# A change to a kernel

A Trainium2 kernel in raw Bass. Each change is traced through the code before it is run; then its result is given, and at the end why.

## The inputs

From the reference program:

~~~python
D_MODEL = 1024
BATCH = 1
SEQ = 512
DEPTH = 1
DEC_BATCH = 1
DEC_SEQ = 32
PAST_LEN = 512
CHUNK = 64
MIX_WIDTH = D_MODEL
WIDTH_A = MIX_WIDTH // 2
WIDTH_B = MIX_WIDTH - WIDTH_A
IN_COLS = 3 * WIDTH_A + 2 * WIDTH_B
CONV_A = 3
CONV_B = 31
N_KEYS = 128
N_EXPERTS = N_KEYS * N_KEYS
PEER_HEADS = 8
PEER_TOPK = 16
D_KEY = 128
PEER_BLOCK = 128
EPS = 1e-6
kernel_name = 'hymba_style_conv_hybrid_peer_stream_step'
_drawn_inputs = setup_inputs
def setup_inputs(seed: int = 0) -> dict:
    key = jax.random.key(seed)
    ks = jax.random.split(key, 20)
    f32 = jnp.float32
    def nrm(k, shape, scale):
        return jax.random.normal(k, shape, f32) * scale
    def gain(k, shape):
        return 1.0 + 0.05 * jax.random.normal(k, shape, f32)
    return {
        'x_prompt': nrm(ks[0], (BATCH, SEQ, D_MODEL), 1.0),
        'x_sample': nrm(ks[1], (DEC_BATCH, DEC_SEQ, D_MODEL), 1.0),
        'cache_conv_a': nrm(ks[2], (DEPTH, DEC_BATCH, CONV_A - 1, WIDTH_A), 1.0),
        'cache_conv_b': nrm(ks[3], (DEPTH, DEC_BATCH, CONV_B - 1, WIDTH_B), 1.0),
        'norm_mix_g': gain(ks[4], (DEPTH, D_MODEL)),
        'w_in': nrm(ks[5], (DEPTH, D_MODEL, IN_COLS), D_MODEL ** -0.5),
        'conv_a_w': nrm(ks[6], (DEPTH, CONV_A, WIDTH_A), CONV_A ** -0.5),
        'conv_b_w': nrm(ks[7], (DEPTH, CONV_B, WIDTH_B), CONV_B ** -0.5),
        'conv_b_b': nrm(ks[8], (DEPTH, WIDTH_B), 0.02),
        'conv_norm_g': gain(ks[9], (DEPTH, WIDTH_B)),
        'conv_norm_b': nrm(ks[10], (DEPTH, WIDTH_B), 0.02),
        'out_norm_a_g': gain(ks[11], (DEPTH, WIDTH_A)),
        'out_norm_b_g': gain(ks[12], (DEPTH, WIDTH_B)),
        'w_out': nrm(ks[13], (DEPTH, MIX_WIDTH, D_MODEL), MIX_WIDTH ** -0.5),
        'norm_ffn_g': gain(ks[14], (DEPTH, D_MODEL)),
        'w_q': nrm(ks[15], (DEPTH, D_MODEL, PEER_HEADS * 2 * D_KEY), D_MODEL ** -0.5),
        'sub_keys': nrm(ks[16], (DEPTH, PEER_HEADS, 2, N_KEYS, D_KEY), D_KEY ** -0.5),
        'u_experts': nrm(ks[17], (DEPTH, N_EXPERTS, D_MODEL), D_MODEL ** -0.5),
        'v_experts': nrm(ks[18], (DEPTH, N_EXPERTS, D_MODEL), PEER_HEADS ** -0.5),
        'final_norm_g': gain(ks[19], (D_MODEL,)),
    }
def setup_inputs(seed=0):
    import zlib
    import numpy as np
    out = dict(_drawn_inputs(seed))
    spreads = {}
    factors = {'conv_norm_b': 3.316}
    for name, (base, spread) in spreads.items():
        noise = np.random.default_rng([zlib.crc32(name.encode()), seed]).standard_normal(out[name].shape)
        drawn = base * np.exp(spread * noise) if base else spread * noise
        out[name] = __import__('jax').numpy.asarray(drawn.astype(out[name].dtype))
    for name, factor in factors.items():
        out[name] = (out[name] * factor).astype(out[name].dtype)
    return out
~~~

## The kernel

This version passes the check below. Parts that the changes do not touch are left out, as marked.

~~~python
from contextlib import ExitStack
import concourse.bass as bass
from concourse import mybir
F32 = mybir.dt.float32
F32R = mybir.dt.float32r
U32 = mybir.dt.uint32
I32 = mybir.dt.int32
F16 = mybir.dt.float16
ALU = mybir.AluOpType
ACT = mybir.ActivationFunctionType
AX_X = mybir.AxisListType.X
P = 128
D = 1024
KC = D // P
T_PROMPT, T_SAMPLE = 512, 32
T = T_PROMPT + T_SAMPLE
HALF = T // 2
WIDTH = 512
WC = WIDTH // P
TAPS_A, TAPS_B = 3, 31
HIST_A, HIST_B = TAPS_A - 1, TAPS_B - 1
PAD_A = 2 * HIST_A + T
PAD_B = 2 * HIST_B + T
HEADS, TOPK, NKEYS = 8, 16, 128
TILES = T // P
EPS = 1e-6
HALF_D = D // 2
SQ_X = KC
# ... lines 29 to 33 left out
N_IN, N_OUT, N_Q = 5 * WC, KC, 2 * HEADS
# ... lines 35 to 40 left out
GATE_PIECES = 3
OUTPUTS = 2 * KC
FIRST_OUT = N_IN
# ... lines 44 to 50 left out
TILE_AT = tuple(t * P for t in range(TILES))
DTILES = TILES - 1
PACKED = GATHERED - P
PACKED_AT = T - PACKED
PARTS = P // PACKED
PACKED_HEADS = HEADS // PARTS
GT = 32
GTS = DENSE // GT
BATCH = 4
# ... lines 60 to 101 left out
N_CACHE = CACHE_A + WC * 2 * HIST_B
def build(nc, stream, x_t, params, sub_keys, u_rows, v_rows, final_g, y_dense, y_rows, caches):
    gates_dram = nc.dram_tensor("gates_dram", (GTS, P, NKEYS, GT), F32, kind="Internal").ap()
    acts_dram = nc.dram_tensor("acts_dram", (N_U // QUARTER, P, QUARTER * DENSE), F32, kind="Internal").ap()
    with ExitStack() as ctx:
        def sb_in(stack, name, shape, dt=F32):
            return stack.enter_context(nc.sbuf_tensor(name, shape, dt))
        def sb(name, shape, dt=F32):
            return sb_in(ctx, name, shape, dt)
        def sem(name):
            return ctx.enter_context(nc.semaphore(name))
        par = sb("par", [P, N_PARAMS])
        hid = sb("hid", [P, KC, T])
        moving = ExitStack()
        mov_hi = sb_in(moving, "mov_hi", [P, KC, T], F32R)
        mov_lo = sb_in(moving, "mov_lo", [P, KC, T], F32R)
# ... lines 118 to 122 left out
        sq_f = sb("sq_f", [P, DTILES, D])
        gain_rows = sb("gain_rows", [P, D])
        y_rows_sb = sb("y_rows_sb", [P, D])
        moving_rest = sb("moving_rest", [P, 2 * KC * T - 2 * KC * DENSE - 2 * D])
        raw = sb("raw", [P, RING, KC * P])
        w_hi = sb("w_hi", [P, RING, KC * P], F32R)
        w_lo = sb("w_lo", [P, RING, KC * P], F32R)
        ones = sb("ones", [P, P])
        eps = sb("eps", [P, 1])
        iota_i = sb("iota_i", [P, P], I32)
        ident = sb("ident", [P, P])
        ident_half = sb("ident_half", [P, P], F16)
        twice_iota = sb("twice_iota", [P, P, 2], F16)
        products = ExitStack()
        prod = sb_in(products, "prod", [P, 2, DENSE])
        products.close()
        first_scores = ExitStack()
        scores_g0 = sb_in(first_scores, "scores_g0", [P, HEADS // 2, 2 * NKEYS])
        first_scores.close()
# ... lines 142 to 147 stand in the diff
        pad_b = sb_in(mixer, "pad_b", [P, WC, PAD_B])
        conv = sb_in(mixer, "conv", [P, PAD_B])
        nrm = sb_in(mixer, "nrm", [P, KC, T])
        sq = sb_in(mixer, "sq", [P, KC, T])
        mixer.close()
        queries = ExitStack()
        q_ring = sb_in(queries, "q_ring", [P, RING, T])
        queries.close()
        act_ring = sb("act_ring", [P, RING, DENSE])
        sums_x = sb("sums_x", [P, D])
        gate = sb("gate", [P, GATE_ROWS, TOPK])
# ... lines 159 to 161 left out
        sums = sb("sums", [P, D])
# ... lines 163 to 211 left out
        ps_misc = ctx.enter_context(nc.psum_tensor("ps_misc", [P, 4, 512], F32))
# ... lines 213 to 216 left out
        hi_made = sem("hi_made")
        lo_made = sem("lo_made")
        low_made = sem("low_made")
        unit_done = sem("unit_done")
        act_took = sem("act_took")
        dve_took = sem("dve_took")
        consts_made = sem("consts_made")
        iota_made = sem("iota_made")
        ident_made = sem("ident_made")
        sq_made = sem("sq_made")
        out_half_done = sem("out_half_done")
        late_out_done = sem("late_out_done")
        hid_made = sem("hid_made")
        sum_done = sem("sum_done")
# ... lines 231 to 236 stand in the diff
        mov_hi_made = sem("mov_hi_made")
        mov_lo_made = sem("mov_lo_made")
        low_odd_made = sem("low_odd_made")
        in_scaled = sem("in_scaled")
        sigmoid_made = sem("sigmoid_made")
        pool_step = sem("pool_step")
        pad_a_made = sem("pad_a_made")
        taps_made = sem("taps_made")
        pads_ready = sem("pads_ready")
        conv_b_made = sem("conv_b_made")
        ya_made = sem("ya_made")
        centred = sem("centred")
        scaled_b = sem("scaled_b")
        silu_made = sem("silu_made")
        cache_made = sem("cache_made")
        cache_saved = sem("cache_saved")
# ... lines 253 to 296 left out
        def par_col(name, i, n=1):
            return par[:, PARAMS[name] + i:PARAMS[name] + i + n]
        def halves(ap):
            return ap.rearrange("p (a b) -> p a b", a=2)
        def half(ap, a):
            return ap[:, a * HALF:(a + 1) * HALF]
# ... lines 303 to 306 left out
        rank = ps_misc[:, 3, 64:64 + 2 * DTILES * TOPK].bitcast(U32).rearrange("p (s t k) -> p s t k", s=2, k=TOPK)
        place = ps_misc[:, 3, 192:192 + TOPK]
        def by_slot(n, a, b):
            bank = ps_misc[:, 2 + n // 2].bitcast(F16)
            return bank[:, 512 * (n % 2) + a:512 * (n % 2) + b]
        def value_banks(t):
            return ps_misc[:, 2 * t:2 * t + 2, :] if t < DTILES - 1 else ps_unit[:, 0:2, :]
        def value_row(t):
            return value_banks(t).rearrange("p b n -> p (b n)")
        def wait_split(engine, lap, j, by_dve):
            if by_dve:
                engine.wait_ge(low_made, RING * (lap - LOW_LAP) + j + 1)
            else:
                engine.wait_ge(hi_made, RING * lap + j + 1)
                engine.wait_ge(lo_made, RING * lap + j + 1)
        def unit_psum(j):
            return ps_unit[:, 2 * (j % 2):2 * (j % 2) + 2, 0:HALF]
        def sum_psum(pair_of_banks):
            return ps_misc[:, 2 * pair_of_banks:2 * pair_of_banks + 2, 0:HALF]
# ... lines 326 to 334 stand in the diff
                if not (isinstance(lap, int) and lap == 0):
                    wait_split(sp, lap - 1, j, by_dve)
                src = stream[bass.ds(RING * lap + j, 1)].rearrange("a p n -> p (a n)")
                sp.dma_start(raw[:, j, :], src).then_inc(raw_in[j], 16)
            def load_acts(quarter, s):
                for n in range(2):
                    sp.wait_ge(act_saved[n], 16 * (quarter + 1))
                acts = acts_dram[bass.ds(quarter, 1)].rearrange("a p t -> p (a t)")
                sp.dma_start(acts_in[:, s].rearrange("p a n -> p (a n)"), acts).then_inc(acts_back[s], 16)
            def load_gates(group, s, piece):
                part = slice(piece * GTS // GATE_PIECES, (piece + 1) * GTS // GATE_PIECES)
                g = gates_dram[part, :, bass.ds(GROUP * group, GROUP), :].rearrange("g p e t -> p g (e t)")
                sp.dma_start(gates_in[s][:, part].rearrange("p g e t -> p g (e t)"), g).then_inc(gates_back[s], 16)
            def load_x(k):
                sp.dma_start(hid[:, k], x_t[:, k]).then_inc(x_in[k], 16)
# ... lines 350 to 373 left out
            sp.wait_ge(act_took, N_IN + N_Q + N_U)
# ... lines 375 to 407 left out
            sp.wait_ge(cache_saved, 16)
        @block.gpsimd
        def _(pool):
            nc.gpsimd.memset(ones[:], 1.0).then_inc(consts_made, 1)
            nc.gpsimd.memset(eps[:], EPS).then_inc(consts_made, 1)
            nc.gpsimd.iota(iota_i[:], [[1, P]], base=0, channel_multiplier=0).then_inc(iota_made, 1)
            nc.gpsimd.memset(ident[:], 0.0).then_inc(ident_made, 1)
            pool.wait_ge(ident_made, 1)
            nc.gpsimd.affine_select(out=ident[:], in_=ident[:], compare_op=ALU.not_equal, fill=1.0, base=0,
                                    pattern=[[-1, P]], channel_multiplier=1).then_inc(ident_made, 1)
            def split_low(lap, j):
                pool.wait_ge(raw_in[j], 16 * (lap + 1))
                pool.wait_ge(hi_made, RING * lap + j + 1)
                if not (isinstance(lap, int) and lap == 0):
                    pool.wait_ge(unit_done, RING * (lap - 1) + j + 1)
                nc.gpsimd.tensor_tensor(w_lo[:, j, :], raw[:, j, :], w_hi[:, j, :].bitcast(F32),
                                        ALU.subtract).then_inc(lo_made, 1)
            steps = [0]
            def step(ins):
                ins.then_inc(pool_step, 1)
                steps[0] += 1
                pool.wait_ge(pool_step, steps[0])
            def times(out, a, b):
                return nc.gpsimd.tensor_tensor(out, a, b, ALU.mult)
# ... lines 432 to 436 left out
            for u in range(N_IN):
                if u == 0:
                    split_low(0, 2)
                    split_low(0, 3)
                    pool.wait_ge(rstd_made, 1)
                elif 1 < u < N_IN - 1:
                    split_low((u + 2) // RING, (u + 2) % RING)
                if u == 2:
                    step(times(rstd_2, rstd[:], rstd[:]))
                c, part = (u - 2 * WC) // 3, (u - 2 * WC) % 3
                pool.wait_ge(act_took, u + 1)
                if u == 0:
                    continue
                if u < 2 * WC:
                    times(proj[:, u], proj[:, u], rstd[:]).then_inc(in_scaled, 1)
                    continue
                h, cc, b = (proj[:, 2 * WC + 3 * c + n] for n in range(3))
                if part == 1:
                    step(times(h, h, rstd_2))
                    pool.wait_ge(pads_ready, 1)
                    times(pad_a[:, c, HIST_A:HIST_A + T_PROMPT], h[:, 0:T_PROMPT], cc[:, 0:T_PROMPT])
# ... lines 458 to 463 stand in the diff
                    plus(taps[0], taps[0], taps[1]).then_inc(pool_step, 1)
                    steps[0] += 2
                    pool.wait_ge(pool_step, steps[0])
                    plus(h[:, 0:T_PROMPT], taps[0][:, 0:T_PROMPT], taps[2][:, 0:T_PROMPT])
                    step(plus(h[:, T_PROMPT:T], taps[0][:, HIST_A + T_PROMPT:], taps[2][:, HIST_A + T_PROMPT:]))
                    times(h, h, b).then_inc(ya_made, 1)
            def fetch(n):
                table, s = (u_rows, n) if n < SLOTS else (v_rows, value_slot(n - SLOTS))
                if n == 0:
                    pool.wait_ge(rows_turned, 2)
# ... lines 474 to 482 left out
            for u in range(N_IN + 1, FIRST_U):
# ... lines 484 to 486 left out
                if u == FIRST_Q + 2:
                    for a in range(2):
                        if a == 1:
                            split_low(u // RING, u % RING)
                        for k in range(1, KC, 2):
                            pool.wait_ge(mov_hi_made, (2 + a) * KC + k + 1)
# ... lines 493 to 498 left out
                if u == FIRST_OUT + RING:
                    for c in range(1, WC):
                        pool.wait_ge(sq_made, SQ_X + 2 * WC + c + 1)
                        ins = plus(sq[:, 0], sq[:, 0], sq[:, c])
                        if c < WC - 1:
                            step(ins)
                    ins.then_inc(silu_added, 1)
# ... lines 506 to 513 left out
        def _(pe):
            def unit(lap, j, hi, lo, chunk_ready=None):
                u = RING * lap + j
                pe.wait_ge(hi_made, u + 1)
                pe.wait_ge(lo_made, u + 1)
# ... lines 519 to 527 left out
                last.then_inc(unit_done, 1)
            def channel_sum(src, ks, chunks, to, n_sq=None):
                for k in ks:
                    if n_sq is not None:
                        pe.wait_ge(sq_made, n_sq + k + 1)
                    for a in range(2):
                        last = nc.tensor.matmul(sum_psum(to)[:, a, :], ones[:], src(k)[:, a * HALF:(a + 1) * HALF],
                                                start=(k == 0), stop=(k == chunks - 1))
                    if k == chunks - 1:
                        last.then_inc(sum_done, 1)
            def total(squares, n, last_made, to, halves_of=(0, 1)):
# ... lines 539 to 546 left out
                last.then_inc(sum_done, 1)
            def first_unit():
                pe.wait_ge(hi_made, 1)
# ... lines 550 to 555 left out
                pe.wait_ge(lo_made, 1)
# ... lines 557 to 560 left out
                last.then_inc(unit_done, 1)
            def squares_ready(k):
                for at, n, made, src in ((2, KC, sq_made, sq[:, KC - 1]), (KC - 3, 1, sq_added, sq[:, 0])):
                    if k == at:
                        pe.wait_ge(made, n)
                        for a in range(2):
                            last = nc.tensor.matmul(sum_psum(0)[:, a, :], ones[:], half(src, a),
                                                    start=(k == 2), stop=(k != 2))
                        if k != 2:
                            last.then_inc(sum_done, 1)
            pe.wait_ge(consts_made, 2)
            first_unit()
            for j in range(1, RING):
                if j >= 2:
                    pe.wait_ge(act_took, j - 1)
                unit(0, j, mov_hi, mov_lo, squares_ready if j == 1 else None)
            with pe.Fori(1, N_IN // RING) as lap:
                for j in range(RING):
                    pe.wait_ge(act_took, RING * lap + j - 1)
                    unit(lap, j, mov_hi, mov_lo)
            def out_unit(group, n):
                j = n % RING
                ready = KC + group * WC if n == 0 else None
                u = FIRST_OUT + group * WC + n
                pe.wait_ge(hi_made, u + 1)
# ... lines 586 to 594 stand in the diff
                        if ready and o == 0:
                            pe.wait_ge(mov_hi_made, ready + k + 1)
                            pe.wait_ge(mov_lo_made, ready + k + 1)
                        for m, (w, mov) in enumerate(((w_hi, mov_hi), (w_hi, mov_lo), (w_lo, mov_hi))):
                            for a in range(2):
                                at = (WC * o + k) * P
                                last = nc.tensor.matmul(out[:, a, :], w[:, j, at:at + P],
# ... lines 602 to 621 stand in the diff
            pe.wait_ge(lo_made, FIRST_Q)
            for a in range(2):
                for o in range(2):
                    if a == 0:
                        pe.wait_ge(dve_took, OUTPUTS - 3 + o)
                    for k in range(WC):
                        for m, (w, mov) in enumerate(((w_hi, mov_hi), (w_hi, mov_lo), (w_lo, mov_hi))):
                            at = (WC * o + k) * P
                            last = nc.tensor.matmul(unit_psum(o)[:, a, :], w[:, RING - 1, at:at + P],
                                                    half(mov[:, WC + k], a),
                                                    start=(k == 0 and m == 0), stop=(k == WC - 1 and m == 2))
                    last.then_inc(unit_done if a and o else late_out_done, 1)
            total(sq, 2, (sq_made, SQ_H + KC), 0, (0,))
            total(sq, 3, (sq_made, SQ_H + KC + 2), 0, (1,))
            pe.wait_ge(dve_took, OUTPUTS)
            def first_queries():
                for a in range(2):
                    for j in range(2):
                        if a == 0:
                            pe.wait_ge(hi_made, FIRST_Q + j + 1)
                            pe.wait_ge(lo_made, FIRST_Q + j + 1)
                        for k in range(KC):
                            if j == 0:
                                pe.wait_ge(mov_hi_made, (2 + a) * KC + k + 1)
                                if k % 2:
                                    pe.wait_ge(low_odd_made, (a * KC + k) // 2 + 1)
                                else:
                                    pe.wait_ge(mov_lo_made, 2 * KC + (a * KC + k) // 2 + 1)
# ... lines 650 to 653 left out
                        if a == 1:
                            last.then_inc(unit_done, 1)
            def head_scores(head, s):
                pe.wait_ge(act_took, N_IN + 2 * head + 2)
                if not (isinstance(head, int) and head == 0):
                    pe.wait_ge(scores_took, head)
                for side in range(2):
# ... lines 661 to 664 left out
                    part, at = (head % PARTS) * PACKED, (head // PARTS) * 2 * NKEYS + side * NKEYS
# ... lines 666 to 670 left out
            pe.wait_ge(ident_made, 2)
# ... lines 672 to 727 left out
            def turn(n):
                for t in range(DTILES):
                    src = (ij, gate_parts)[n // 2][:, n % 2, t].rearrange("p h k -> p (h k)")
# ... lines 731 to 807 left out
        def _(act):
            def split_high(lap, j):
                lap, j = lap + j // RING, j % RING
                act.wait_ge(raw_in[j], 16 * (lap + 1))
                if not (isinstance(lap, int) and lap == 0):
                    act.wait_ge(unit_done, RING * (lap - 1) + j + 1)
                nc.scalar.activation(w_hi[:, j, :], raw[:, j, :], ACT.Copy).then_inc(hi_made, 1)
            def take(lap, j, out, func=ACT.Copy):
                act.wait_ge(unit_done, RING * lap + j + 1)
                nc.scalar.activation(halves(out), unit_psum(j % RING), func).then_inc(act_took, 1)
            def root(n, to, scale):
                act.wait_ge(sum_done, n)
                nc.scalar.activation(halves(std[:]), sum_psum(to), ACT.Sqrt, bias=eps[:], scale=scale).then_inc(std_made, 1)
# ... lines 821 to 824 left out
            for k in range(KC):
# ... lines 826 to 828 left out
                nc.scalar.activation(mov_hi[:, k], hid[:, k], ACT.Copy,
                                     scale=par_col("mix_g", k)).then_inc(mov_hi_made, 1)
            split_high(0, 1)
            for k in range(KC):
                nc.scalar.activation(sq[:, k], hid[:, k], ACT.Square).then_inc(sq_made, 1)
# ... lines 834 to 837 left out
            def gates_of(c):
                act.wait_ge(in_scaled, 2 * c + 1)
                nc.scalar.activation(proj[:, 2 * c + 1], proj[:, 2 * c + 1], ACT.Sigmoid).then_inc(sigmoid_made, 1)
            def taps_of(c):
                act.wait_ge(pad_a_made, c + 1)
                for k in range(TAPS_A):
                    last = nc.scalar.activation(tap_product(c, k), pad_a[:, c, k:k + HIST_A + T], ACT.Copy,
                                                scale=par_col("conv_a_w", c * TAPS_A + k))
                last.then_inc(taps_made, 1)
            def squares_a(c):
                act.wait_ge(ya_made, c + 1)
                nc.scalar.activation(sq[:, WC + c], proj[:, 2 * WC + 3 * c], ACT.Square).then_inc(sq_made, 1)
            def group_high(c, src, gain):
                nc.scalar.activation(mov_hi[:, c], src, ACT.Copy, scale=gain).then_inc(mov_hi_made, 1)
            for u in range(N_IN):
                c, part = (u - 2 * WC) // 3, (u - 2 * WC) % 3
                if 0 < u < N_IN - 1:
                    split_high(0, u + 3)
                if u > 2 * WC and part == 2:
                    taps_of(c)
                if u > 0:
                    take(0, u, proj[:, u])
                if u == 1:
                    gates_of(0)
                if 4 <= u <= 2 * WC and u % 2 == 0:
                    gates_of(u // 2 - 1)
                if u > 2 * WC and part == 1 and c > 0:
                    squares_a(c - 1)
            first_out = FIRST_OUT // RING
            act.wait_ge(act_took, N_IN)
            for c in range(WC - 1):
                group_high(c, proj[:, 2 * WC + 3 * c], par_col("out_a_g", c))
            for c in range(WC):
                act.wait_ge(centred, c + 1)
                nc.scalar.activation(sq[:, c], proj[:, 2 * c], ACT.Square).then_inc(sq_made, 1)
# ... lines 873 to 885 stand in the diff
                                     scale=par_col("conv_norm_g", c)).then_inc(silu_made, 1)
            split_high(first_out + 1, 0)
            for c in range(WC):
                act.wait_ge(silu_made, c + 1)
                nc.scalar.activation(sq[:, c], proj[:, 2 * c + 1], ACT.Square).then_inc(sq_made, 1)
# ... lines 891 to 899 stand in the diff
                    split_high(FIRST_Q // RING, n // 2 - 1)
                if n < KC - 2:
                    act.wait_ge(dve_took, KC + n + 1)
                    nc.scalar.activation(sq[:, n], hid[:, n], ACT.Square).then_inc(sq_made, 1)
            for a in range(2):
# ... lines 905 to 911 stand in the diff
                                     scale=1.0 / D).then_inc(std_made, 1)
            for a in range(2):
                if a == 1:
                    split_high(FIRST_Q // RING, 2)
                for k in range(KC):
                    act.wait_ge(nrm_made, a * KC + k + 1)
                    nc.scalar.activation(half(mov_hi[:, k], a), half(nrm[:, k], a), ACT.Copy).then_inc(mov_hi_made, 1)
            def take_scores(head):
                act.wait_ge(scores_done, head + 1)
                nc.scalar.activation(scores_g[head // 4][:, head % 4], ps_misc[:, 1, 2 * NKEYS:4 * NKEYS],
                                     ACT.Copy).then_inc(scores_g_took, 1)
                for bank, t0, t1 in ((0, 0, 2), (1, 2, DTILES)):
                    last = nc.scalar.activation(
                        scores[:, head, t0:t1, :].rearrange("p t n -> p (t n)"),
                        ps_misc[:, bank, 0:2 * NKEYS * (t1 - t0)], ACT.Copy)
                last.then_inc(scores_took, 1)
            def q_unit(n):
# ... lines 929 to 934 left out
                nc.scalar.activation(q_ring[:, n % RING, 0:HALF], ps_unit[:, 0, 0:HALF], ACT.Copy).then_inc(q_half_took, 1)
                act.wait_ge(unit_done, FIRST_Q + n + 1)
                nc.scalar.activation(q_ring[:, n % RING, HALF:T], ps_unit[:, 1, 0:HALF], ACT.Copy).then_inc(act_took, 1)
            tokens = nrm[:, :, PACKED_AT:T].unsqueeze(2).broadcast_to([P, KC, PARTS, PACKED])
            nc.scalar.activation(x_copies[:], tokens, ACT.Copy).then_inc(packed_copied, 1)
            act.wait_ge(mov_lo_made, 3 * KC)
            act.wait_ge(low_odd_made, KC)
            act.dma_start(keys[:], sub_keys).then_inc(keys_in, 16)
            for n in range(N_Q):
                q_unit(n)
                if n == 1:
                    act.wait_ge(act_took, N_IN + 2)
                    for m, dst in enumerate((x_rows, x_rows_x[:])):
                        act.wait_ge(rows_turned, m + 1)
                        nc.scalar.activation(dst.rearrange("p (b n) -> p b n", b=2), ps_misc[:, 2 * m:2 * m + 2, :],
                                             ACT.Copy).then_inc(rows_in_made, 1)
                if n >= 2 and n % 2 == 0:
                    take_scores(n // 2 - 1)
            def spill(lap, pair):
                act.wait_ge(act_took, N_IN + N_Q + RING * lap + 2 * pair + 2)
# ... lines 955 to 957 left out
            def u_unit(lap, j, first=False, between=None):
# ... lines 959 to 963 left out
                act.wait_ge(unit_done, FIRST_U + RING * lap + j + 1)
                nc.scalar.activation(act_ring[:, j], dense_psum(j), ACT.Gelu).then_inc(act_took, 1)
# ... lines 966 to 1018 left out
            for v in range(N_V):
# ... lines 1020 to 1026 left out
                if v == LAST_SUM + 2:
                    act.wait_ge(row_sum_made, 1)
                    nc.scalar.activation(row_std[:, 0:1], row_sum[:, 0:1], ACT.Sqrt, bias=eps[:],
                                         scale=1.0 / D).then_inc(row_std_made, 1)
                if v == LAST_SUM + 7:
                    act.wait_ge(row_sum_made, 2)
                    nc.scalar.activation(row_std[0:PACKED, 1:2], row_sum[0:PACKED, 1:2], ACT.Sqrt, bias=eps[0:PACKED],
                                         scale=1.0 / D).then_inc(row_std_made, 1)
            for t in range(DTILES - 1):
# ... lines 1036 to 1039 left out
                nc.scalar.activation(tile_std[:, t:t + 1], tile_sum[:, t:t + 1], ACT.Sqrt, bias=eps[:],
                                     scale=1.0 / D).then_inc(tile_std_made, 1)
# ... lines 1042 to 1048 left out
            nc.scalar.activation(tile_std[:, t:t + 1], tile_sum[:, t + 1:t + 2], ACT.Sqrt, bias=last_bias[:],
                                 scale=1.0 / D).then_inc(tile_std_made, 1)
# ... lines 1051 to 1053 left out
        def _(dve):
            count = {"n": 0, "loop": 0}
            def step(ins):
                ins.then_inc(dve_step, 1)
                count["n"] += 1
            def settle():
                dve.wait_ge(dve_step, count["n"] + count["loop"])
# ... lines 1061 to 1064 left out
            def mov_low(n0, k, src, gain):
                dve.wait_ge(mov_hi_made, n0 + 1)
                nc.vector.scalar_tensor_tensor(out=mov_lo[:, k], in0=src, scalar=gain, in1=mov_hi[:, k].bitcast(F32),
                                               op0=ALU.mult, op1=ALU.subtract).then_inc(mov_lo_made, 1)
            def add_square(squares, k, n_sq=None):
                if n_sq:
                    dve.wait_ge(sq_made, n_sq)
                settle()
                ins = nc.vector.tensor_tensor(squares[:, 0], squares[:, 0], squares[:, k], ALU.add)
                if k == KC - 2:
                    ins.then_inc(sq_added, 1)
                else:
                    step(ins)
            def reciprocal(n, out):
                dve.wait_ge(std_made, n)
                nc.vector.reciprocal(out, std[:]).then_inc(rstd_made, 1)
# ... lines 1081 to 1095 left out
            def conv_b(c):
# ... lines 1097 to 1112 left out
                step(last)
                settle()
                for at, to, m in pieces:
                    last = nc.vector.tensor_tensor(proj[:, 2 * c, to:to + m], proj[:, 2 * c, to:to + m],
                                                   tap_sums[1][:, at:at + m], ALU.add)
                last.then_inc(conv_b_made, 1)
            for c in range(WC):
                if c == 0:
                    dve.wait_ge(act_took, 1)
                    dve.wait_ge(rstd_made, 1)
                    step(nc.vector.tensor_tensor(proj[:, 0], proj[:, 0], rstd[:], ALU.mult))
                    settle()
                else:
                    dve.wait_ge(in_scaled, 2 * c)
                dve.wait_ge(sigmoid_made, c + 1)
                nc.vector.tensor_tensor(pad_b[:, c, HIST_B:HIST_B + T_PROMPT], proj[:, 2 * c, 0:T_PROMPT],
                                        proj[:, 2 * c + 1, 0:T_PROMPT], ALU.mult)
                step(nc.vector.tensor_tensor(pad_b[:, c, 2 * HIST_B + T_PROMPT:PAD_B], proj[:, 2 * c, T_PROMPT:T],
# ... lines 1131 to 1142 stand in the diff
                if c < WC - 2:
# ... lines 1144 to 1157 stand in the diff
                    dve.wait_ge(unit_done, n + 1)
                else:
                    dve.wait_ge(out_half_done, q // 2 + 1)
                k = q % KC
                step(nc.vector.tensor_tensor(out_psum(q), out_psum(q), halves(factor), ALU.mult))
# ... lines 1163 to 1183 stand in the diff
                if q > KC + 1:
                    add_square(sq, q - KC - 1, SQ_H + q - KC)
            add_square(sq, KC - 3, SQ_H + KC - 2)
            settle()
            for a in range(2):
                for o in range(2):
                    k = KC - 2 + o
                    if a and o:
# ... lines 1192 to 1215 stand in the diff
                                                   op0=ALU.mult, op1=ALU.mult).then_inc(nrm_made, 1)
                    if k % 2:
                        dve.wait_ge(mov_hi_made, (2 + a) * KC + k)
                        dve.wait_ge(nrm_made, a * KC + k)
                        nc.vector.tensor_tensor(half(mov_lo[:, k - 1], a), half(nrm[:, k - 1], a),
                                                half(mov_hi[:, k - 1], a).bitcast(F32),
                                                ALU.subtract).then_inc(mov_lo_made, 1)
            dve.wait_ge(iota_made, 1)
            dve.wait_ge(mov_lo_made, 3 * KC)
            dve.wait_ge(low_odd_made, KC)
            dve.wait_ge(ident_made, 2)
            nc.vector.tensor_copy(ident_half[:], ident[:])
            nc.vector.tensor_copy(twice_iota[:], iota_i[:].unsqueeze(2).broadcast_to([P, P, 2]))
            LOWEST = -3.0e38
            def dot(n):
# ... lines 1231 to 1237 left out
                nc.vector.tensor_tensor_reduce(out=rows[:, n % ROWS_RING, :], in0=rows[:, n % ROWS_RING, :], in1=x_rows,
                                               scale=1.0, scalar=0.0, op0=ALU.mult, op1=ALU.add,
                                               accum_out=dots[:, n:n + 1]).then_inc(row_used, 1)
            def add_row(m):
# ... lines 1242 to 1245 left out
                nc.vector.scalar_tensor_tensor(out=total[:], in0=rows[:, n % ROWS_RING, :], scalar=weight[:, s:s + 1],
                                               in1=total[:], op0=ALU.mult, op1=ALU.add).then_inc(row_used, 1)
# ... lines 1248 to 1341 left out
            def dots_between(n):
                first = done[0]
# ... lines 1344 to 1374 left out
            def hot_batch(n):
# ... lines 1376 to 1379 left out
                def by_token(m):
                    at = by_slot(m, BATCH * n, BATCH * (n + 1)).rearrange("p (g x) -> p g x", x=2)
# ... lines 1382 to 1487 left out
            for h in range(2):
                part = slice(h * HALF_D, (h + 1) * HALF_D)
                scale_rows(t, y_sb[:, t, part], value_banks(t)[:, h, :], part)
def kernel(x_prompt, x_sample, cache_conv_a, cache_conv_b, norm_mix_g, w_in, conv_a_w, conv_b_w, conv_b_b,
# ... lines 1492 to 1523 left out
    ins = [nc.dram_tensor(name, a.shape, mybir.dt.from_np(a.dtype), kind="ExternalInput").ap()
# ... lines 1525 to 1527 left out
    caches = nc.dram_tensor("caches", (P, N_CACHE), F32, kind="ExternalOutput").ap()
# ... lines 1529 to 1536 left out
~~~

## The check

Each version is built for the chip and then run in the instruction-level simulator with its race detector on. The run must end, and the outputs must be finite and agree with the reference within bounds. A version can fail by a data race, a semaphore race, a deadlock, NaN or inf, wrong values, a read of memory that it has not written, or a refusal by the build. The simulator fills memory that was never written with NaN and refuses most reads of bytes that still belong to an earlier tile.

## Change 1, to the kernel above

~~~diff
--- before.py
+++ after.py
@@ -142,6 +142,8 @@
         std = sb("std", [P, T])
         rstd = sb("rstd", [P, T])
         cache_out = sb("cache_out", [P, N_CACHE])
+        std_col = sb("std_col", [P, 3, TILES + 1])
+        rstd_col = sb("rstd_col", [P, 3, TILES + 1])
         mixer = ExitStack()
         proj = sb_in(mixer, "proj", [P, N_IN, T])
         pad_a = sb_in(mixer, "pad_a", [P, WC, PAD_A])
@@ -231,6 +233,11 @@
         std_made = sem("std_made")
         sq_added = sem("sq_added")
         a_added = sem("a_added")
+        taps_added = sem("taps_added")
+        col_std_made = sem("col_std_made")
+        col_rstd_made = sem("col_rstd_made")
+        spread = sem("spread")
+        spread_took = sem("spread_took")
         silu_added = sem("silu_added")
         rstd_made = sem("rstd_made")
         nrm_made = sem("nrm_made")
@@ -326,9 +333,15 @@
         def tap_product(c, k):
             at = (k + TAPS_A * (c % 2)) * PAD_A
             return nrm[:].rearrange("p k t -> p (k t)")[:, at:at + HIST_A + T]
+        SPREAD_B, SPREAD_A, SPREAD_SILU = 0, 1, 1
+        def column_sums(to):
+            return ps_misc[:, 2 * to + 1, HALF:HALF + TILES + 1]
+        def spread_psum(to):
+            return ps_misc[:, 2 * to:2 * to + 2, :].rearrange("p b n -> p (b n)")[:, 0:T]
         tap_sums = [ps_misc[:, 2 * n:2 * n + 2, :].rearrange("p b n -> p (b n)")[:, 0:HIST_B + T] for n in range(2)]
         def out_psum(q):
             return sum_psum(q - 2) if q in (2, 3) else unit_psum(q)
+        rstd_a, rstd_b, last_part = proj[:, 2 * WC + 1], proj[:, 2 * WC + 2], (proj[:, 2 * WC + 4], proj[:, 2 * WC + 5])
         @block.sync
         def _(sp):
             def load(lap, j, by_dve=False):
@@ -458,6 +471,11 @@
                     times(pad_a[:, c, 2 * HIST_A + T_PROMPT:PAD_A], h[:, T_PROMPT:T],
                           cc[:, T_PROMPT:T]).then_inc(pad_a_made, 1)
                 if part == 2:
+                    if c == WC - 1:
+                        step(times(b, b, rstd[:]))
+                        pool.wait_ge(taps_added, 1)
+                        times(h, h, b).then_inc(ya_made, 1)
+                        continue
                     times(b, b, rstd[:]).then_inc(pool_step, 1)
                     pool.wait_ge(taps_made, c + 1)
                     taps = [tap_product(c, k) for k in range(TAPS_A)]
@@ -586,9 +604,11 @@
                 pe.wait_ge(lo_made, u + 1)
                 for o in range(2):
                     q = KC * group + 2 * n + o
-                    if q in (2, 3):
-                        pe.wait_ge(std_made, 5 - q)
-                    elif q > 3:
+                    if q == 2:
+                        pe.wait_ge(scaled_b, WC)
+                    elif q == 3:
+                        pe.wait_ge(spread_took, 1)
+                    else:
                         pe.wait_ge(dve_took, q - 3 if q < 6 else q - 1)
                     out = out_psum(q)
                     for k in range(WC):
@@ -602,20 +622,61 @@
                                                         mov[:, WC * group + k, a * HALF:(a + 1) * HALF],
                                                         start=(k == 0 and m == 0), stop=(k == WC - 1 and m == 2))
                     last.then_inc(unit_done if o else out_half_done, 1)
+            def first_out(o, w, mov, k, first=False, last=False):
+                at = (WC * o + k) * P
+                for a in range(2):
+                    ins = nc.tensor.matmul(out_psum(o)[:, a, :], w[:, 0, at:at + P], half(mov[:, k], a),
+                                           start=first, stop=last)
+                return ins
+            def column_sum(squares, to):
+                for t, at in enumerate(TILE_AT + (T - P,)):
+                    for n, src in enumerate(squares):
+                        ins = nc.tensor.matmul(column_sums(to)[:, t:t + 1], src[:, at:at + P], ones[:, 0:1],
+                                               start=(n == 0), stop=(n == len(squares) - 1))
+                ins.then_inc(sum_done, 1)
+            def spread_columns(n, to):
+                pe.wait_ge(col_rstd_made, n + 1)
+                for t, at in enumerate(TILE_AT + (T_PROMPT,)):
+                    size = min(P, T - at)
+                    ins = nc.tensor.matmul(spread_psum(to)[:, at:at + size], rstd_col[:, n, t:t + 1].broadcast_to([P, P]),
+                                           ident[:, P - size:P], start=True, stop=True)
+                ins.then_inc(spread, 1)
             pe.wait_ge(conv_b_made, WC)
             channel_sum(lambda c: proj[:, 2 * c], range(WC), WC, 0)
-            channel_sum(lambda c: sq[:, c], range(WC), WC, 1, SQ_X + WC - 1)
+            pe.wait_ge(act_took, N_IN)
+            pe.wait_ge(hi_made, FIRST_OUT + 1)
+            pe.wait_ge(lo_made, FIRST_OUT + 1)
+            for k in range(WC - 1):
+                pe.wait_ge(mov_hi_made, KC + k + 1)
+                for o in range(2):
+                    first_out(o, w_hi, mov_hi, k, first=(k == 0))
+                    first_out(o, w_lo, mov_hi, k)
+            pe.wait_ge(sq_made, SQ_X + 2 * WC - 1)
+            column_sum([sq[:, c] for c in range(WC)], SPREAD_B)
             pe.wait_ge(a_added, 1)
+            pe.wait_ge(mov_hi_made, KC + WC)
+            for o in range(2):
+                first_out(o, w_hi, mov_hi, WC - 1)
+                first_out(o, w_lo, mov_hi, WC - 1)
             pe.wait_ge(sq_made, SQ_X + 2 * WC)
-            channel_sum(lambda n: sq[:, (WC, KC - 1)[n]], range(2), 2, 0)
-            pe.wait_ge(act_took, N_IN)
-            out_unit(0, 0)
+            column_sum([sq[:, WC], sq[:, KC - 1]], SPREAD_A)
+            pe.wait_ge(ident_made, 2)
+            spread_columns(0, SPREAD_B)
+            for k in range(WC):
+                pe.wait_ge(mov_lo_made, KC + k + 1)
+                ins = first_out(0, w_hi, mov_lo, k, last=(k == WC - 1))
+            ins.then_inc(out_half_done, 1)
+            spread_columns(1, SPREAD_A)
+            for k in range(WC):
+                ins = first_out(1, w_hi, mov_lo, k, last=(k == WC - 1))
+            ins.then_inc(unit_done, 1)
             out_unit(0, 1)
             out_unit(0, 2)
             pe.wait_ge(dve_took, WC)
             pe.wait_ge(silu_added, 1)
-            channel_sum(lambda c: sq[:, c], (0,), 1, 1)
+            column_sum([sq[:, 0]], SPREAD_SILU)
             out_unit(0, 3)
+            spread_columns(2, SPREAD_SILU)
             for n in range(WC - 1):
                 out_unit(1, n)
             pe.wait_ge(hi_made, FIRST_Q)
@@ -873,13 +934,18 @@
             act.wait_ge(ya_made, WC)
             group_high(WC - 1, proj[:, 2 * WC + 3 * (WC - 1)], par_col("out_a_g", WC - 1))
             squares_a(WC - 1)
-            root(3, 1, 1.0 / WIDTH)
+            def column_root(n, to):
+                act.wait_ge(sum_done, 3 + n)
+                nc.scalar.activation(std_col[:, n], column_sums(to), ACT.Sqrt, bias=eps[:],
+                                     scale=1.0 / WIDTH).then_inc(col_std_made, 1)
+            def take_spread(n, to, out):
+                act.wait_ge(spread, n + 1)
+                nc.scalar.activation(out, spread_psum(to), ACT.Copy).then_inc(spread_took, 1)
+            column_root(0, SPREAD_B)
+            column_root(1, SPREAD_A)
             split_high(first_out, 2)
+            take_spread(1, SPREAD_A, rstd_a)
             split_high(first_out, 3)
-            act.wait_ge(rstd_made, 2)
-            root(4, 0, 1.0 / WIDTH)
-            act.wait_ge(cache_made, 1)
-            act.dma_start(caches, cache_out[:]).then_inc(cache_saved, 16)
             for c in range(WC):
                 act.wait_ge(scaled_b, c + 1)
                 nc.scalar.activation(proj[:, 2 * c + 1], proj[:, 2 * c], ACT.Silu, bias=par_col("conv_norm_b", c),
@@ -891,9 +957,11 @@
             for c in range(WC):
                 group_high(WC + c, proj[:, 2 * c + 1], par_col("out_b_g", c))
             split_high(first_out + 1, 1)
-            act.wait_ge(rstd_made, 3)
-            root(5, 1, 1.0 / WIDTH)
+            column_root(2, SPREAD_SILU)
             split_high(first_out + 1, 2)
+            act.wait_ge(cache_made, 1)
+            act.dma_start(caches, cache_out[:]).then_inc(cache_saved, 16)
+            take_spread(2, SPREAD_SILU, rstd_b)
             split_high(first_out + 1, 3)
             for n in range(KC):
                 if n in (2, 4):
@@ -905,7 +973,6 @@
                 for n in (KC - 2, KC - 1):
                     act.wait_ge(hid_made, n - (KC - 2) + 2 * a + 1)
                     nc.scalar.activation(half(sq[:, n], a), half(hid[:, n], a), ACT.Square).then_inc(sq_made, 1)
-            act.wait_ge(rstd_made, 4)
             for a in range(2):
                 act.wait_ge(sum_done, 6 + a)
                 nc.scalar.activation(half(std[:], a), sum_psum(0)[:, a, :], ACT.Sqrt, bias=eps[:],
@@ -1131,12 +1198,6 @@
                                              proj[:, 2 * c + 1, T_PROMPT:T], ALU.mult))
                 settle()
                 conv_b(c)
-            for c in range(WC - 1):
-                mov_low(KC + c, c, proj[:, 2 * WC + 3 * c], par_col("out_a_g", c))
-            dve.wait_ge(sum_done, 2)
-            for c in range(WC):
-                nc.vector.scalar_tensor_tensor(out=halves(proj[:, 2 * c]), in0=sum_psum(0), scalar=-1.0 / WIDTH,
-                                               in1=halves(proj[:, 2 * c]), op0=ALU.mult, op1=ALU.add).then_inc(centred, 1)
             for c in range(1, WC - 1):
                 dve.wait_ge(sq_made, SQ_X + c + 1)
                 ins = nc.vector.tensor_tensor(sq[:, WC], sq[:, WC], sq[:, WC + c], ALU.add)
@@ -1144,14 +1205,38 @@
                     step(ins)
                     settle()
             ins.then_inc(a_added, 1)
-            mov_low(KC + WC - 1, WC - 1, proj[:, 2 * WC + 3 * (WC - 1)], par_col("out_a_g", WC - 1))
+            dve.wait_ge(taps_made, WC)
+            taps, h = [tap_product(WC - 1, k) for k in range(TAPS_A)], proj[:, 2 * WC + 3 * (WC - 1)]
+            step(nc.vector.tensor_tensor(taps[0], taps[0], taps[1], ALU.add))
+            settle()
+            dve.wait_ge(pad_a_made, WC)
+            nc.vector.tensor_tensor(h[:, T_PROMPT:T], taps[0][:, HIST_A + T_PROMPT:], taps[2][:, HIST_A + T_PROMPT:],
+                                    ALU.add)
+            nc.vector.tensor_tensor(h[:, 0:T_PROMPT], taps[0][:, 0:T_PROMPT], taps[2][:, 0:T_PROMPT],
+                                    ALU.add).then_inc(taps_added, 1)
+            for c in range(2):
+                mov_low(KC + c, c, proj[:, 2 * WC + 3 * c], par_col("out_a_g", c))
+            dve.wait_ge(sum_done, 2)
+            for c in range(WC):
+                nc.vector.scalar_tensor_tensor(out=halves(proj[:, 2 * c]), in0=sum_psum(0), scalar=-1.0 / WIDTH,
+                                               in1=halves(proj[:, 2 * c]), op0=ALU.mult, op1=ALU.add).then_inc(centred, 1)
+            for c in range(2, WC):
+                mov_low(KC + c, c, proj[:, 2 * WC + 3 * c], par_col("out_a_g", c))
+            def column_reciprocal(n):
+                dve.wait_ge(col_std_made, n + 1)
+                nc.vector.reciprocal(rstd_col[:, n], std_col[:, n]).then_inc(col_rstd_made, 1)
+            column_reciprocal(0)
+            column_reciprocal(1)
+            dve.wait_ge(spread, 1)
+            dve.wait_ge(centred, WC)
+            for c in range(WC):
+                nc.vector.tensor_tensor(proj[:, 2 * c], proj[:, 2 * c], spread_psum(SPREAD_B), ALU.mult).then_inc(scaled_b, 1)
             dve.wait_ge(pad_a_made, WC)
             for pad, hist, at in ((pad_a, HIST_A, 0), (pad_b, HIST_B, CACHE_A)):
                 out = cache_out[:, at:at + WC * 2 * hist].rearrange("p (c s n) -> p c s n", c=WC, s=2)
                 nc.vector.tensor_copy(out[:, :, 0, :], pad[:, :, T_PROMPT:T_PROMPT + hist])
                 last = nc.vector.tensor_copy(out[:, :, 1, :], pad[:, :, 2 * hist + T - hist:2 * hist + T])
             last.then_inc(cache_made, 1)
-            rstd_a, rstd_b, part = proj[:, 2 * WC + 1], proj[:, 2 * WC + 2], (proj[:, 2 * WC + 4], proj[:, 2 * WC + 5])
             def add_output(q, factor):
                 n = FIRST_OUT + q // 2
                 if q % 2:
@@ -1163,21 +1248,15 @@
                 settle()
                 dve.wait_ge(dve_took, q)
                 nc.vector.tensor_tensor(halves(hid[:, k]), halves(hid[:, k]), out_psum(q), ALU.add).then_inc(dve_took, 1)
-            reciprocal(2, rstd[:])
-            dve.wait_ge(rstd_made, 2)
-            dve.wait_ge(centred, WC)
-            for c in range(WC):
-                nc.vector.tensor_tensor(proj[:, 2 * c], proj[:, 2 * c], rstd[:], ALU.mult).then_inc(scaled_b, 1)
-            reciprocal(3, rstd_a)
-            dve.wait_ge(rstd_made, 3)
+            dve.wait_ge(spread_took, 1)
             for q in range(KC - 2):
                 add_output(q, rstd_a)
             for c in range(WC):
                 mov_low(KC + WC + c, WC + c, proj[:, 2 * c + 1], par_col("out_b_g", c))
+            column_reciprocal(2)
             for q in range(KC - 2, KC):
                 add_output(q, rstd_a)
-            reciprocal(4, rstd_b)
-            dve.wait_ge(rstd_made, 4)
+            dve.wait_ge(spread_took, 2)
             settle()
             for q in range(KC, OUTPUTS - 2):
                 add_output(q, rstd_b)
@@ -1192,24 +1271,24 @@
                         dve.wait_ge(unit_done, FIRST_Q)
                     else:
                         dve.wait_ge(late_out_done, 2 * a + o + 1)
-                    ins = nc.vector.tensor_tensor(half(part[o], a), unit_psum(o)[:, a, :], half(rstd_b, a), ALU.mult)
+                    ins = nc.vector.tensor_tensor(half(last_part[o], a), unit_psum(o)[:, a, :], half(rstd_b, a), ALU.mult)
                     if a:
                         ins.then_inc(dve_took, 1)
                         dve.wait_ge(dve_took, OUTPUTS - 1 + o)
                     else:
                         step(ins)
                         settle()
-                    nc.vector.tensor_tensor(half(hid[:, k], a), half(hid[:, k], a), half(part[o], a),
+                    nc.vector.tensor_tensor(half(hid[:, k], a), half(hid[:, k], a), half(last_part[o], a),
                                             ALU.add).then_inc(hid_made, 1)
                 dve.wait_ge(sq_made, SQ_H + KC - 1 + 2 * a)
                 nc.vector.tensor_tensor(half(sq[:, 0], a), half(sq[:, 0], a), half(sq[:, KC - 2], a),
                                         ALU.add).then_inc(sq_added, 1)
             dve.wait_ge(hid_made, 4)
             for a in range(2):
-                dve.wait_ge(std_made, 5 + a)
+                dve.wait_ge(std_made, 2 + a)
                 rstd_f = ps_misc[:, 2 + a, 0:HALF]
                 nc.vector.reciprocal(rstd_f, half(std[:], a)).then_inc(rstd_made, 1)
-                dve.wait_ge(rstd_made, 5 + a)
+                dve.wait_ge(rstd_made, 2 + a)
                 for k in range(KC):
                     nc.vector.scalar_tensor_tensor(out=half(nrm[:, k], a), in0=half(hid[:, k], a),
                                                    scalar=par_col("ffn_g", k), in1=rstd_f,
~~~

### Trace

1. Hunks in order.
- `std_col`, `rstd_col` [128, 3, 5], persistent SBUF.
- New semaphores `taps_added`, `col_std_made`, `col_rstd_made`, `spread`, `spread_took`.
- Views `column_sums` (bank 2·to+1, columns 272:277) and `spread_psum` (banks 2·to, 2·to+1). `rstd_a`, `rstd_b`, `last_part` are proj 9, 10 and (12, 13).
- Pool: for c=3 the tap sums move to DVE.
- PE: new waits for q=2 and 3; `out_unit(0, 0)` is split into `first_out`; column sums and spreads replace three channel sums.
- ACT: `column_root` and `take_spread` replace `root` 3 to 5. The `rstd_made` waits go and the cache DMA moves.
- DVE: `a_added` and the tap sums come first, mean removal is later, and column reciprocals replace full ones. `std_made` and `rstd_made` are renumbered to 2+a.

2. Shapes. T=544 and TILES=4. `TILE_AT + (T - P,)` gives 0, 128, 256, 384, 416. A [128 channels, 128 tokens] stationary against `ones[:, 0:1]` gives [128, 1] with tokens on partitions. The spread at 512 has size 32 and uses `ident[:, 96:128]`. Column 4 at partition 96 is token 416+96=512, which is correct. With lhsT[k,m]=rstd[k] and identity as the moving operand, out[m,n]=rstd[n]. Outputs at 0..511 stay in one bank, and 512..543 go to columns 0:32 of the next, so no matmul crosses a bank. All operands are F32 in SBUF, and K and M are 128.

3. Is accumulation disturbed? Each column t finishes its own squares (4, 2 or 1) before t+1 starts. A later start clears bits in the bank, not data, so earlier columns keep their values. The `first_out` groups stay open in `ps_unit` while column sums go to `ps_misc`, which are different banks. For o=0 and o=1, k=0 `w_hi` starts the group and k=3 `mov_lo` stops it; all 12 products per half are present.

4. Bank 1 reuse: the mean in `sum_psum(0)` covers bank 1 columns 0:272, and PE then writes columns 272:277 there. Could DVE still be reading? PE waits `sq_made` 15 = 8 x squares + 3 `squares_a` + 4 centred squares. Each centred square waited `centred` c+1, so the reads are over. Bank 3 held `tap_sums[1]`, and PE waited `conv_b_made` 4.

5. Spread 0 overwrites banks 0 and 1 after `col_rstd_made` 1, which follows ACT's read of `column_sums(0)`. DVE reads it for `scaled_b`, and q=2 waits `scaled_b` 4. Spread 1 waits `col_rstd_made` 2, ACT copies it, and q=3 waits `spread_took` 1. The silu sum writes bank 3 after `dve_took` 4, meaning q=3 is consumed. Spread 2 follows `col_rstd_made` 3. The later DVE write of `rstd_f` in banks 2 and 3 is behind `spread_took` 2. Every two-engine handover there has a semaphore.

6. Remaining PSUM waits: q=4 and 5 wait `dve_took` 1 and 2; q=6 waits 5 and q=7 waits 6; q=8 waits 7. The bare `else` would give q=0 a negative wait, but `out_unit(0, 0)` is no longer called.

7. Counts. `sum_done`: x 1, mean 2, then B 3, A 4, silu 5, and totals 6 and 7. `column_root` waits 3+n and the totals 6+a. `std_made`: root 1, then 2 and 3, matching `2 + a`. `rstd_made`: 1, then 2 and 3. A wait on an old number in omitted lines cannot be ruled out; the printed ones agree. Removed `act.wait_ge(rstd_made, 4)` guarded `std`. Now `std` was read by `reciprocal` 1, which DVE waited for at c=0 before everything leading to `sum_done` 6, and last by Pool's multiplies of h by `rstd_2`, which come before `ya_made` 4, and ACT waited for that.

8. Pool c=3. `step(times(b, b, rstd[:]))` adds one and waits for it, so the counter holds. `rstd` is no longer overwritten, so this read is safe. DVE waits `taps_made` 4 before touching slots 3..5 of `nrm`; Pool's c=2 uses slots 0..2. In-place `taps[0]` gets `step` and `settle`. h=proj 17 was read by Pool for `pad_a`; `pad_a_made` 4 comes before DVE's write. Is the first, unsignalled Pool multiply over too? Each Q7 core goes through Pool instructions in turn on its own partitions, and the signal needs all eight cores, so it is. Pool multiplies after `taps_added`; the 32-column write precedes the signalled one on DVE's FIFO queue.

9. Deadlock around c=3. `a_added` needs `sq_made` 11, from `squares_a(2)` at u=18, which needs `ya_made` 3; Pool gives that before its c=3 wait. `taps_of(3)` runs at u=19 after `pad_a_made` 4, from Pool at u=18. DVE then signals `taps_added`, runs `mov_low` for c=0, 1 (`mov_hi_made` 10, given before ACT's `centred` waits), and centres. ACT squares, waits `ya_made` 4, and gives `mov_hi_made` 12. DVE finishes `mov_low` 2 and 3. No cycle.

10. Onward: PE gives `sum_done` 3 and 4; ACT takes both roots; DVE takes both reciprocals; PE spreads 0, needs `mov_lo_made` 12, then spreads 1. ACT's `split_high(first_out, 2)` needs `unit_done` 19, already reached. `take_spread(1)` needs `spread` 2. For silu, ACT's `split_high(first_out + 1, 1)` needs `unit_done` 22, from `out_unit(0, 1)`. DVE's `column_reciprocal(2)` sits after q=5, which unit 22 supplies; PE's q=7 needs `dve_took` 6, already given. `take_spread(2)` waits for PE past unit 23, whose high part was split earlier. Low splits beyond unit 20 are in omitted Pool lines.

11. SBUF reuse. ACT's silu squares overwrite sq 0..3 after `sum_done` 3 was waited. Hidden-state squares follow `sum_done` 5. ACT writes proj 9 and 10, read by Pool for c=0; ACT waited `pad_a_made` and `ya_made` long before. DVE scales proj 2c after `spread` 1, which follows ACT's squares through `sq_made` 15, and after `centred` 4 for its own writes. `mov_lo` is overwritten behind `mov_hi_made`, itself behind `act_took` 20. `ident` is behind `ident_made` 2. The two new tensors add about 120 bytes of data per partition; the full total cannot be formed.

12. Weighing: no printed line gives a fault. The riskiest access is the spread over the bank pairs that held means and column sums; `pe.wait_ge(col_rstd_made, n + 1)` and, for q=2 and 3, `scaled_b` and `spread_took` close it. What remains is omitted waits on renumbered semaphores and builder rules for the zero-step stationary operand, where the Trainium skill does not say. The forecast is a pass.

Verdict before the run: it passes the check (chance of passing: 82 in 100).

### Result

The version passed the check. It also gave the right result on a Trainium2 chip.

## Why change 1 passed

A near version failed with a data race:

~~~text
PsumBankConflict: PSUM bank conflict (core 0): PE WRITE(ps_misc) and the earlier DVE READ(ps_misc) both use PSUM bank 7, partitions 0-31, and nothing orders them: the earlier instruction is DVE instruction #195 and engine PE is only synchronized with DVE instructions through #191.
Prior Instruction I-8839 : DVE TensorTensor wait:S[dve_took]>=3 out=[dt.float32@hid_set+1632:[[4352, 128], [1, 544]]] in=[dt.float32@hid_set+1632:[[4352, 128], [1, 544]], dt.float32@ps_misc_set+1024:[[2048, 128], [512, 2], [1, 272]]] op=AluOpType.add  update:S[dve_took]++1
[cut]
~~~

From that version to this one:

~~~diff
--- before.py
+++ after.py
@@ -673,4 +673,5 @@
             out_unit(0, 1)
             out_unit(0, 2)
+            pe.wait_ge(dve_took, WC)
             pe.wait_ge(silu_added, 1)
             column_sum([sq[:, 0]], SPREAD_SILU)
~~~

The easiest place to break is the third column sum. `column_sum([sq[:, 0]], SPREAD_SILU)` writes `ps_misc` bank 3, columns 272:277. Output q=3 lives in `sum_psum(1)`, banks 2 and 3, columns 0:272. The columns are disjoint but the bank is shared, and the Trainium skill says to guard PSUM by bank and quadrant, not by address. `pe.wait_ge(dve_took, WC)` closes it: the fourth increment comes from q=3's final add into `hid`.

The near version lacks only that line. Its message names DVE #195, a TensorTensor add waiting `dve_took` >= 3 and reading `ps_misc` at 1024 (banks 2 and 3), against a PE write in PSUM bank 7. That read is q=3's. The PE write is likely the silu column sum.

The other waits do not reach that far. `out_unit(0, 2)` waits only for `dve_took` 1 and 2, which fits "only synchronized with DVE instructions through #191": q=2 and q=3 take two instructions each, 192 to 195. `silu_added` descends from `scaled_b`, which DVE signals before any `add_output`. The wait for 5 in `out_unit(0, 3)` comes after the sum.

The trace in hindsight. The forecast was right. Step 5 decided it: "The silu sum writes bank 3 after `dve_took` 4, meaning q=3 is consumed", exactly the order that the near version lacks. Step 6 recounts correctly that q=4 and q=5 wait only for 1 and 2. Step 12 names the spreads as riskiest, while the near run shows the column sum's wait to be as necessary.



The pass settles, for this build and simulator, the doubts about omitted waits on renumbered semaphores (step 7), the omitted low splits (step 10), the SBUF total (step 11) and the zero-step stationary operand (step 12). The run on the chip gave the right result too. Those doubts concerned left-out lines and, for the stationary operand, a builder rule, so the printed lines alone could not close them.

To carry over. When a small matmul result is placed in unused columns of a PSUM bank that another engine still reads, check that PE waits for the last read of that whole bank, and count which increment that read gives.
